# A change to a kernel

A Trainium2 kernel in Tile for eight cores. Each change is traced through the code before it is run; then its result is given, and at the end why.

## The inputs

From the reference program:

~~~python
D_MODEL = 1024
BATCH = 1
SEQ = 512
DEPTH = 2
CHUNK = 64
Q_BLOCK = 128
EPS = 1e-6
GLA_WIDTH = D_MODEL // 2
GLA_HEADS = 4
GLA_DK = GLA_WIDTH // 2 // GLA_HEADS
GLA_DV = GLA_WIDTH // GLA_HEADS
GLA_RANK = 16
GLA_TAU = 16.0
DIFF_WIDTH = D_MODEL - GLA_WIDTH
DIFF_HEADS = 4
DIFF_DH = DIFF_WIDTH // DIFF_HEADS // 2
DIFF_DV = 2 * DIFF_DH
D_FF = ((8 * D_MODEL // 3 + 127) // 128) * 128
CONV_W = 3
IN_SPLITS = (GLA_HEADS * GLA_DK, GLA_HEADS * GLA_DK, GLA_WIDTH, GLA_WIDTH, GLA_RANK,
             2 * DIFF_HEADS * DIFF_DH, 2 * DIFF_HEADS * DIFF_DH, DIFF_HEADS * DIFF_DV)
IN_COLS = sum(IN_SPLITS)
kernel_name = "hybrid_gla_diffattn_convffn_chunk_causal"
_drawn_inputs = setup_float32
def setup_float32(seed: int = 0) -> dict:
    key = jax.random.key(0)
    ks = jax.random.split(key, 20)
    f32 = jnp.float32
    nrm = lambda k, shape, s: jax.random.normal(k, shape, f32) * s
    res_scale = (2 * DEPTH) ** -0.5
    return {
        "x": jax.random.normal(ks[0], (BATCH, SEQ, D_MODEL), f32),
        "norm1_g": 1.0 + nrm(ks[1], (DEPTH, D_MODEL), 0.02),
        "w_in": nrm(ks[2], (DEPTH, D_MODEL, IN_COLS), D_MODEL ** -0.5),
        "gla_w_gk_up": nrm(ks[3], (DEPTH, GLA_RANK, GLA_HEADS * GLA_DK), GLA_RANK ** -0.5),
        "gla_b_gk": nrm(ks[4], (DEPTH, GLA_HEADS * GLA_DK), 0.1),
        "gla_norm_g": 1.0 + nrm(ks[5], (DEPTH, GLA_DV), 0.02),
        "diff_q_norm_g": 1.0 + nrm(ks[6], (DEPTH, DIFF_DH), 0.02),
        "diff_k_norm_g": 1.0 + nrm(ks[7], (DEPTH, DIFF_DH), 0.02),
        "diff_lam_q1": nrm(ks[8], (DEPTH, DIFF_DH), 0.1),
        "diff_lam_k1": nrm(ks[9], (DEPTH, DIFF_DH), 0.1),
        "diff_lam_q2": nrm(ks[10], (DEPTH, DIFF_DH), 0.1),
        "diff_lam_k2": nrm(ks[11], (DEPTH, DIFF_DH), 0.1),
        "diff_sub_g": 1.0 + nrm(ks[12], (DEPTH, DIFF_DV), 0.02),
        "w_out": nrm(ks[13], (DEPTH, D_MODEL, D_MODEL), D_MODEL ** -0.5 * res_scale),
        "norm2_g": 1.0 + nrm(ks[14], (DEPTH, D_MODEL), 0.02),
        "ffn_w_up": nrm(ks[15], (DEPTH, D_MODEL, 2 * D_FF), D_MODEL ** -0.5),
        "ffn_conv_w": nrm(ks[16], (DEPTH, CONV_W, 2 * D_FF), CONV_W ** -0.5),
        "ffn_conv_b": nrm(ks[17], (DEPTH, 2 * D_FF), 0.02),
        "ffn_w_down": nrm(ks[18], (DEPTH, D_FF, D_MODEL), D_FF ** -0.5 * res_scale),
    }
def setup_float32(seed=0):
    import zlib
    import numpy as np
    out = dict(_drawn_inputs(seed))
    spreads = {}
    factors = {'norm1_g': 3.041,
     'gla_b_gk': 4.268,
     'gla_norm_g': 8.0,
     'diff_q_norm_g': 7.536,
     'diff_k_norm_g': 7.431,
     'diff_lam_q1': 4.458,
     'diff_lam_q2': 3.177,
     'diff_lam_k2': 4.015,
     'diff_sub_g': 21.966,
     'norm2_g': 4.877,
     'ffn_conv_b': 4.993}
    for name, (base, spread) in spreads.items():
        noise = np.random.default_rng([zlib.crc32(name.encode()), seed]).standard_normal(out[name].shape)
        drawn = base * np.exp(spread * noise) if base else spread * noise
        out[name] = __import__('jax').numpy.asarray(drawn.astype(out[name].dtype))
    for name, factor in factors.items():
        out[name] = (out[name] * factor).astype(out[name].dtype)
    return out
def setup_inputs():
    return {k: jnp.asarray(v).astype(jnp.bfloat16) for k, v in setup_float32(0).items()}
~~~

## The kernel

This version passes the check below. Parts that the changes do not touch are left out, as marked.

~~~python
import math
import numpy as np
import concourse.bass as bass
from concourse import mybir
from concourse.masks import make_identity
BF = mybir.dt.bfloat16
F16 = mybir.dt.float16
F32 = mybir.dt.float32
F32R = mybir.dt.float32r
OP = mybir.AluOpType
AF = mybir.ActivationFunctionType
AX = mybir.AxisListType
CORES = ("core_a", "core_b", "hbm")
XS = 16.0
EPS = 1e-6
NEG = -1e30
T = 256
NB = (8, 8, 6)
def input_shard_spec():
    return {
        "x": (None, None, CORES),
        "norm1_g": (None, CORES),
        "norm2_g": (None, CORES),
        "w_out": (None, None, CORES),
        "ffn_w_down": (None, None, CORES),
    }
def kernel(tc, ins, outs):
    nc = tc.nc
    out = outs[0]
    pid = nc.partition_id()
# ... lines 31 to 33 left out
    with ExitStack() as st:
        const = st.enter_context(tc.sbuf_pool(name="const", bufs=1))
        wts = st.enter_context(tc.sbuf_pool(name="wts", bufs=1))
        rx = st.enter_context(tc.sbuf_pool(name="rx", bufs=1))
        wk = st.enter_context(tc.sbuf_pool(name="wk", bufs=2))
# ... lines 39 to 42 left out
        def psA(shape, dt=F32):
            return pA.tile(shape, dt, name="psA", tag="A")
        def psB(shape, dt=F32):
            return pB.tile(shape, dt, name="psB", tag="B")
        K = tc.keep_in_program_order
        xin = const.tile([128, 4, 128], BF, name="xin")
        nc.sync.dma_start(out=xin[:], in_=ins["x"][0].rearrange("(p t) f -> p t f", t=4))
        rowsA = const.tile([4, 128], BF, name="rowsA")
        nc.scalar.dma_start(out=rowsA[0:2, :], in_=ins["norm1_g"][:, :])
        nc.scalar.dma_start(out=rowsA[2:4, :], in_=ins["norm2_g"][:, :])
        w0 = wts.tile([128, 8, 400], BF, name="win0")
        nc.scalar.dma_start(out=w0[:, :, 256:272], in_=ins["w_in"][0][:, 1536:1552].rearrange("(k p) n -> p k n", p=128))
        lamv = const.tile([1, 4, 128], BF, name="lamv")
# ... lines 56 to 65 left out
        c32 = const.tile([128, 130], F32, name="c32")
        wsrc = const.tile([128, 512], BF, name="wsrc")
        nc.vector.memset(wsrc[:], 1.0)
        idb = const.tile([128, 128], BF, name="idb")
        make_identity(nc, idb[:])
        def warm(n):
            pw = psB([128, 512])
            for _ in range(n):
                K(nc.tensor.matmul(pw[:], wsrc[:, 0:128], wsrc[:], start=True, stop=True))
        def dep(later, earlier, sync=False):
            tc.add_manual_dep(later.ins, earlier.ins.name, mybir.DependencyInfo(
                mybir.DependencyClass.Sync if sync else mybir.DependencyClass.NoSync,
                mybir.DependencyReason.DATA), reason="order")
        def load_win(l, after=None):
            w = w0 if l == 0 else wts.tile([128, 8, 400], BF, name=f"win{l}")
# ... lines 81 to 94 left out
        def load_rest(l, after):
            wu = wts.tile([128, 8, 704], BF, name=f"wu{l}")
# ... lines 97 to 102 left out
            wo = wts.tile([128, 8, 128], BF, name=f"wo{l}")
# ... lines 104 to 106 left out
            for i in range(3):
                t = wts.tile([128, NB[i], 128], BF, name=f"wd{l}{i}")
# ... lines 109 to 116 left out
        rowsB = const.tile([8, 128], BF, name="rowsB")
        rowsC = const.tile([16, 352], BF, name="rowsC")
        wgk = const.tile([17, 2, 64], BF, name="wgk")
        def load_small():
            nc.sync.dma_start(out=rowsB[0:2, :], in_=ins["gla_norm_g"][:, :])
            nc.sync.dma_start(out=rowsB[2:4, :], in_=ins["diff_sub_g"][:, :])
            for r, nm in ((4, "diff_q_norm_g"), (6, "diff_k_norm_g")):
                nc.sync.dma_start(out=rowsB[r:r + 2, :].rearrange("p (j d) -> p j d", j=2),
                                  in_=ins[nm][:, :].unsqueeze(1).to_broadcast([2, 2, 64]))
            nc.sync.dma_start(out=c32[:], in_=ctab[:, :])
            nc.sync.dma_start(out=wgk[0:16, :, :],
# ... lines 128 to 131 left out
            cbv = ins["ffn_conv_b"][:, :].rearrange("l (h n) -> (l h) n", h=2)
            nc.sync.dma_start(out=rowsC[0:12, :], in_=cwv[:, bass.ds(pid * 352, 352)])
            nc.sync.dma_start(out=rowsC[12:16, :], in_=cbv[:, bass.ds(pid * 352, 352)])
        eps = const.tile([128, 1], F32, name="eps")
        nc.vector.memset(eps[:], EPS)
        ln16 = const.tile([128, 1], F32, name="ln16")
        nc.vector.memset(ln16[:], math.log(XS))
        zero = const.tile([128, 1], F32, name="zero")
        nc.vector.memset(zero[:], 0.0)
        one = const.tile([128, 1], F32, name="one")
        nc.vector.memset(one[:], 1.0)
        onesq = wsrc[:, 0:128]
        onesb = wsrc[:, 0:1]
        ones8 = const.tile([8, 128], F32, name="ones8")
        nc.vector.memset(ones8[:], 1.0)
        ones8r = const.tile([8, 128], F32R, name="ones8r")
        nc.vector.tensor_copy(ones8r[:], ones8[:])
        dum = const.tile([1, 8], F32, name="dum")
        id32t = const.tile([128, 128], F32, name="id32")
        nc.gpsimd.tensor_copy(id32t[:], idb[:])
        id32 = id32t[:]
        id16t = const.tile([128, 128], F16, name="id16")
        nc.gpsimd.tensor_copy(id16t[:], idb[:])
        id16 = id16t[:]
        cst16 = const.tile([128, 130], F16, name="cst16")
        tri = cst16[:, 0:128]
        ind = cst16[:, 128:130]
        mrow = const.tile([128, 128], BF, name="mrow")
        nc.gpsimd.memset(mrow[:], 0.0)
        nc.gpsimd.memset(mrow[:, 0:64], NEG)
        lowT = [const.tile([17, T], F16, name=f"lowT{f}") for f in range(2)]
        for f in range(2):
            nc.gpsimd.memset(lowT[f][:], 1.0)
        zS = const.tile([64, 128], F32, name="zS")
        nc.gpsimd.memset(zS[:], 0.0)
        urs = [[const.tile([128, 2 + 512], F16, name=f"ur{hv}{i}") for i in range(3)] for hv in range(2)]
        for hv in range(2):
            for i in range(3):
                nc.gpsimd.memset(urs[hv][i][:, 0:2], 0.0)
        colA = const.tile([128, 4], F32, name="colA")
        g1 = [colA[:, l:l + 1] for l in range(2)]
        g2 = [colA[:, 2 + l:3 + l] for l in range(2)]
        linit = [0.8 - 0.6 * math.exp(-0.3 * l) for l in range(2)]
        colB = const.tile([128, 56], F32, name="colB")
        gqk = const.tile([128, 2], F32, name="gqk")
        subg = const.tile([128, 2], F32, name="subg")
        nlam = const.tile([128, 2], F32, name="nlam")
        glag = [colB[:, l:l + 1] for l in range(2)]
        def prep_rows():
            pt = psB([128, 8], BF)
            K(nc.tensor.transpose(pt[:], rowsB[:], idb[0:8, 0:8]))
            return pt
        def prep_cols(pt):
            K(nc.vector.tensor_copy(colB[:, 0:8], pt[:]))
        def prep_diff():
            K(nc.vector.tensor_tensor(out=gqk[:], in0=colB[:, 4:6], in1=colB[:, 6:8], op=OP.mult))
            K(nc.vector.tensor_scalar(out=gqk[:], in0=gqk[:], scalar1=0.125, scalar2=None, op0=OP.mult))
            for l in range(2):
                K(nc.vector.tensor_scalar(out=subg[:, l:l + 1], in0=colB[:, 2 + l:3 + l], scalar1=1.0 - linit[l],
                                          scalar2=None, op0=OP.mult))
        def prep_conv():
            pt = psB([128, 48], BF)
            for i in range(3):
                n = 16 * NB[i]
                K(nc.tensor.transpose(pt[0:n, 16 * i:16 + 16 * i], rowsC[:, 128 * i:128 * i + n], idb[0:16, 0:16]))
            nc.vector.tensor_copy(colB[:, 8:40], pt[:, 0:32])
            nc.vector.tensor_copy(colB[0:96, 40:56], pt[0:96, 32:48])
        lp = const.tile([1, 2, 128], F32, name="lp")
        le = const.tile([1, 4], F32, name="le")
        nl1 = const.tile([1, 2], F32, name="nl1")
        def prep_lam_early(gate):
            for k in range(2):
                dep(nc.vector.tensor_tensor(out=lp[:, k, :], in0=lamv[:, 2 * k, :], in1=lamv[:, 2 * k + 1, :],
                                            op=OP.mult), gate)
            ls = const.tile([1, 4], F32, name="ls")
            nc.vector.tensor_reduce(out=ls[:], in_=lp[:].rearrange("p k (l d) -> p (k l) d", l=2), axis=AX.X, op=OP.add)
            nc.scalar.activation(out=le[:], in_=ls[:], func=AF.Exp)
            for l in range(2):
                nc.vector.tensor_scalar(out=nl1[:, l:l + 1], in0=le[:, 2 + l:3 + l], scalar1=le[:, l:l + 1],
                                        scalar2=-linit[l], op0=OP.subtract, op1=OP.add)
        def prep_lam():
            pt = psB([128, 2])
            K(nc.tensor.matmul(pt[:], ones8[0:1, :], nl1[:], start=True, stop=True))
            K(nc.vector.tensor_copy(nlam[:], pt[:]))
        def conv_cols(l, hv, i):
            base = 8 + 16 * i
            c = [colB[:, base + l * 6 + j * 2 + hv:base + l * 6 + j * 2 + hv + 1] for j in range(3)]
            return c, colB[:, base + 12 + l * 2 + hv:base + 12 + l * 2 + hv + 1]
        hT = [[rx.tile([128, 8, T], F16, name=f"hT{e}_{f}") for f in range(2)] for e in range(2)] * 2
        ssg = [[rx.tile([8, T], F32R, name=f"ssg{e}_{f}") for f in range(2)] for e in range(4)]
        oT = [[rx.tile([128, 8, T], F16, name=f"oT{f}") for f in range(2)]] * 2
        aT = [[[rx.tile([128, NB[i], T], F16, name=f"aT{f}_{i}") for i in range(3)] for f in range(2)]] * 2
        fin = [rx.tile([128, 2, 8, 128], BF, name=f"fin{f}") for f in range(2)]
# ... lines 225 to 228 left out
        NS = 8 + 8 + 4 + 12 + 4
        cc = st.enter_context(tc.collective(replica_groups=[list(range(8))], shared_outs=every, sems=NS))
        semi = iter(range(NS))
        def gather(dst, src, pat):
            s = cc.sems[next(semi)]
            sz = dict(a=16) if "(a b)" in pat else None
            inc = cc.remote_dma_broadcast_einops(dst, src, remote_sem=s, repeat=pat, sizes=sz)
            trig = cc.last_trigger
            cc.wait_inc(s, inc, acquire=[dst])
            return trig
        xT = [wk.tile([128, T], F32, name=f"xT{f}") for f in range(2)]
        sscopy = []
        def send_ss(e, f, sq):
            ps = psB([1, T])
            K(nc.tensor.matmul(ps[:], onesb, sq[:], start=True, stop=True))
            ss = wk.tile([1, T], F32R, name="ss")
            sscopy.append(nc.vector.tensor_copy(ss[:], ps[:]))
            return gather(ssg[e][f][:], ss[:], "R p f -> S (R p) f")
        def square(x):
            sq = wk.tile([128, T], BF, name="sq")
            nc.scalar.activation(out=sq[:], in_=x[:], func=AF.Square)
            return sq
# ... lines 251 to 258 left out
        for f in range(2):
            nc.vector.tensor_copy(xT[f][:].rearrange("p (q t) -> p t q", t=4), pt[:, :, 64 * f:64 * f + 64])
            xg = wk.tile([128, T], F16, name="xg")
# ... lines 262 to 269 left out
        prep_lam_early(sscopy[-1])
        def rstd(dst, src, n, bias=None):
            nc.scalar.activation(out=dst, in_=src, func=AF.Ln, scale=1.0 / n, bias=eps[0:dst.shape[0], :])
            return nc.scalar.activation(out=dst, in_=dst, func=AF.Exp, scale=-0.5,
                                 bias=(bias if bias is not None else zero)[0:dst.shape[0], :])
        def psres(f):
            ps = psA([128, T])
            K(nc.tensor.matmul(ps[:], id32, xT[f][:], start=True, stop=False))
            return ps
        def residual(e, f, ps, gcol):
            xg = wk.tile([128, T], F16, name="xg")
            nc.vector.tensor_scalar(out=xg[:], in0=ps[:], scalar1=gcol, scalar2=None, op0=OP.mult)
            gather(hT[e][f][:], xg[:], "R p f -> S p R f")
            sq = square(ps)
            xn = wk.tile([128, T], F32, name=f"xT{f}")
            nc.vector.tensor_copy(xn[:], ps[:])
            xT[f] = xn
            return sq
        lastsilu = None
        for l in range(2):
            e1, e2 = 2 * l, 2 * l + 1
            w = win[l]
            if l == 0:
                rest[0] = load_rest(0, gate)
            if l == 0:
                win[1] = load_win(1, gate)
            pre = nc.scalar.preload_act_table_set("natural_log_exp_and_others")
            if lastsilu is not None:
                dep(pre, lastsilu)
            opay = [wk.tile([128, T], F16, name=f"opay{f}") for f in range(2)]
            rs = [wk.tile([128, 2], F32, name=f"rs{f}") for f in range(2)]
            rl = [wk.tile([128, 2], F32, name=f"rl{f}") for f in range(2)]
            LV = [wk1.tile([128, 2, 144], F16, name=f"LV{f}") for f in range(2)]
            pps = {}
            ptc = None
            def ptile(t):
                f, tt = t // 2, t % 2
                pps[t] = psA([128, 400])
                for k in range(8):
                    K(nc.tensor.matmul(pps[t][:], hT[e1][f][:, k, tt * 128:tt * 128 + 128], w[:, k, :],
                                       start=k == 0, stop=k == 7))
            def psum_ss(f):
                pss = psB([128, 2, 2])
                for t2 in range(2):
                    K(nc.tensor.matmul(pss[:, t2, :], ssg[e1][f][:, t2 * 128:t2 * 128 + 128], ones8r[:, 0:2],
                                       start=True, stop=True))
                return pss
            def rs_act(f, pss):
                a_ = K(nc.scalar.activation(out=rl[f][:], in_=pss[:, :, 0], func=AF.Ln, scale=1.0 / 1024, bias=eps[:]))
                K(nc.scalar.activation(out=rs[f][:], in_=rl[f][:], func=AF.Exp, scale=-0.5, bias=ln16[:]))
                return a_
            def head():
                ptile(0)
                dep(rs_act(0, psum_ss(0)), pre)
                ptile(1)
            if l == 1:
                gate = send_ss(2, 1, sqn[1])
                rest[1] = load_rest(1, gate)
            wo, wu, wd = rest[l]
            with tc.If(pid < 4) as arm:
                A32 = [wk1.tile([128, 2, 256], F32, name=f"A32{f}") for f in range(2)]
                rc = [wk1.tile([128, 2, 128], F32, name=f"rc{f}") for f in range(2)]
                q16 = [wk1.tile([128, 2, 64], F16, name=f"q16{f}") for f in range(2)]
                qT = [wk1.tile([64, 2, 128], F16, name=f"qT{f}") for f in range(2)]
                az = [wk1.tile([128, 128], F32, name=f"az{f}") for f in range(2)]
                la = [wk1.tile([128, 128], F16, name=f"la{f}") for f in range(2)]
                es = [wk1.tile([128, 2, 64], F32, name=f"es{f}") for f in range(2)]
                dec = [wk1.tile([64, 4], F32, name=f"dec{f}") for f in range(2)]
                kd = [wk1.tile([128, 2, 64], F16, name=f"kd{f}") for f in range(2)]
                sr = [wk1.tile([128, 2, 128], F32, name=f"sr{f}") for f in range(2)]
                Sall = wk1.tile([64, 8, 128], F32, name="Sall")
                S16s = [wk1.tile([64, 2, 128], F16, name=f"S16{i}") for i in range(4)]
                zp, sfp, tdp, pof, kvc = {}, {}, {}, {}, {}
                def evac(t):
                    f, tt = t // 2, t % 2
                    K(nc.vector.tensor_scalar(out=A32[f][:, tt, :], in0=pps[t][:, 0:256], scalar1=rs[f][:, tt:tt + 1],
                                              scalar2=None, op0=OP.mult))
                    K(nc.scalar.activation(out=LV[f][:, tt, :], in_=pps[t][:, 256:400], func=AF.Copy,
                                           scale=rs[f][:, tt:tt + 1]))
                def pool_rq(f):
                    r_ = nc.gpsimd.tensor_scalar(out=rc[f][:], in0=A32[f][:, :, 128:256], scalar1=-40.0, scalar2=None,
                                                 op0=OP.max)
                    dep(r_, gate)
                    r_ = nc.gpsimd.tensor_scalar(out=q16[f][:], in0=A32[f][:, :, 0:64], scalar1=0.125, scalar2=1.0,
                                                 op0=OP.mult, op1=OP.mult)
                    dep(r_, gate)
                def low(f):
                    pl = psB([16, 2, 128], F16)
                    for tt in range(2):
                        K(nc.tensor.transpose(pl[:, tt, :], LV[f][:, tt, 0:16], id16))
                    K(nc.vector.tensor_copy(lowT[f][0:16, :], pl[:].rearrange("p t c -> p (t c)")))
                def zmm(f):
                    zp[f] = psA([128, 2, 64])
                    for tt in range(2):
                        K(nc.tensor.matmul(zp[f][:, tt, :], lowT[f][:, tt * 128:tt * 128 + 128], wgk[:, l, :],
                                           start=True, stop=True))
                def qtr(f):
                    pq = psB([64, 2, 128], F16)
                    for tt in range(2):
                        K(nc.tensor.transpose(pq[:, tt, :], q16[f][:, tt, :], id16))
                    K(nc.vector.tensor_copy(qT[f][:], pq[:]))
                def lsig(f):
                    zf = zp[f][:].rearrange("p t d -> p (t d)")
                    K(nc.scalar.activation(out=az[f][:], in_=zf, func=AF.Abs))
                    K(nc.scalar.activation(out=az[f][:], in_=az[f][:], func=AF.Exp, scale=-1.0))
                    K(nc.scalar.activation(out=az[f][:], in_=az[f][:], func=AF.Ln, bias=one[:]))
                    K(nc.vector.scalar_tensor_tensor(out=la[f][:], in0=zf, scalar=0.0, in1=az[f][:], op0=OP.min,
                                                     op1=OP.subtract))
                def cums(f):
                    sfp[f] = psA([128, 128])
                    K(nc.tensor.matmul(sfp[f][:], tri, la[f][:], start=True, stop=True))
                    tdp[f] = psB([64, 4])
                    for tt in range(2):
                        K(nc.tensor.matmul(tdp[f][:, 2 * tt:2 * tt + 2], la[f][:, tt * 64:tt * 64 + 64], ind,
                                           start=True, stop=True))
                    K(nc.scalar.activation(out=es[f][:].rearrange("p t d -> p (t d)"), in_=sfp[f][:], func=AF.Exp))
                    K(nc.scalar.activation(out=dec[f][:], in_=tdp[f][:], func=AF.Exp))
                def kdec(f):
                    K(nc.vector.tensor_tensor(out=kd[f][:], in0=A32[f][:, :, 64:128], in1=es[f][:], op=OP.mult))
                def kvmm(f):
                    kvc[f] = [psA([64, 2, 128]) for c in range(2)]
                    for tt in range(2):
                        for c in range(2):
                            K(nc.tensor.matmul(kvc[f][c][:, tt, :], kd[f][64 * c:64 * c + 64, tt, :],
                                               LV[f][64 * c:64 * c + 64, tt, 16:144], start=True, stop=True))
                    pof[f] = psA([128, 2, 128])
                def r1(f):
                    K(nc.scalar.activation(out=rc[f][:], in_=rc[f][:], func=AF.Exp, scale=-1.0))
                def r2(f):
                    K(nc.scalar.activation(out=rc[f][:], in_=rc[f][:], func=AF.Ln, bias=one[:]))
                    K(nc.scalar.activation(out=rc[f][:], in_=rc[f][:], func=AF.Exp, scale=-1.0))
                    nc.gpsimd.tensor_tensor(out=sr[f][:], in0=rc[f][:], in1=A32[f][:, :, 128:256], op=OP.mult)
                osq = [wk.tile([128, 2, 128], F32, name="osqg") for f in range(2)]
                oss = [wk.tile([128, 2], F32, name="oss") for f in range(2)]
                def step(t):
                    for n in (2 * t, 2 * t + 1):
                        K(nc.vector.scalar_tensor_tensor(out=Sall[:, n, :], in0=zS[:] if n == 0 else Sall[:, n - 1, :],
                                                         scalar=dec[n // 4][:, n % 4:n % 4 + 1],
                                                         in1=kvc[n // 4][n % 2][:, n // 2 % 2, :],
                                                         op0=OP.mult, op1=OP.add))
                    K(nc.scalar.activation(out=S16s[t][:], in_=Sall[:, 2 * t:2 * t + 2, :], func=AF.Copy))
                    for c in range(2):
                        K(nc.tensor.matmul(pof[t // 2][64 * c:64 * c + 64, t % 2, :], qT[t // 2][:, t % 2, 64 * c:64 * c + 64],
                                           S16s[t][:, c, :], start=True, stop=True))
                def fin_a(f):
                    K(nc.scalar.activation(out=osq[f][:], in_=pof[f][:], func=AF.Square))
                def fin_b(f):
                    K(nc.vector.tensor_reduce(out=oss[f][:], in_=osq[f][:], axis=AX.X, op=OP.add))
                    K(nc.scalar.activation(out=oss[f][:], in_=oss[f][:], func=AF.Ln, scale=1.0 / 128, bias=eps[:]))
                    K(nc.scalar.activation(out=oss[f][:], in_=oss[f][:], func=AF.Exp, scale=-0.5, bias=zero[:]))
                def fin_c(f):
                    on = wk.tile([128, 2, 128], F16, name="on")
                    pt = psB([128, 2, 128], F16)
                    for tt in range(2):
                        K(nc.vector.scalar_tensor_tensor(out=on[:, tt, :], in0=pof[f][:, tt, :],
                                                         scalar=oss[f][:, tt:tt + 1], in1=sr[f][:, tt, :],
                                                         op0=OP.mult, op1=OP.mult))
                        K(nc.tensor.transpose(pt[:, tt, :], on[:, tt, :], id16))
                    K(nc.vector.tensor_scalar(out=opay[f][:], in0=pt[:].rearrange("p t c -> p (t c)"),
                                              scalar1=glag[l], scalar2=None, op0=OP.mult))
                head()
                evac(0)
                evac(1)
                ptile(2)
                pss1 = psum_ss(1)
                pool_rq(0)
                if l == 0:
                    prep_cols(prep_rows())
                    dep(nc.gpsimd.tensor_copy(cst16[:], c32[:]), gate)
                low(0)
                r1(0)
                ptile(3)
                rs_act(1, pss1)
                qtr(0)
                zmm(0)
                evac(2)
                lsig(0)
                evac(3)
                pool_rq(1)
                cums(0)
                kdec(0)
                low(1)
                r2(0)
                kvmm(0)
                zmm(1)
                qtr(1)
                lsig(1)
                step(0)
                cums(1)
                kdec(1)
                step(1)
                fin_a(0)
                kvmm(1)
                r1(1)
                fin_b(0)
                step(2)
                r2(1)
                step(3)
                fin_c(0)
                fin_a(1)
                fin_b(1)
                fin_c(1)
            with arm.Else():
                qT32 = [wk1.tile([128, 128], F32, name=f"qT32{t}") for t in range(4)]
                kT32 = [wk1.tile([128, 128], F32, name=f"kT32{t}") for t in range(4)]
                lrs = [wk1.tile([128, 2], F32, name=f"lrs{f}") for f in range(2)]
                sqt, s4, qks, pqs = {}, {}, {}, {}
                pof = []
                sv = {}
                def lnrs(f):
                    K(nc.vector.tensor_scalar(out=lrs[f][:], in0=rl[f][:], scalar1=-0.5, scalar2=math.log(XS),
                                              op0=OP.mult, op1=OP.add))
                def sqv(t):
                    f, tt = t // 2, t % 2
                    sqt[t] = wk.tile([128, 4, 64], F32, name="qksq")
                    s4[t] = wk.tile([128, 4], F32, name="s4")
                    K(nc.scalar.activation(out=sqt[t][:].rearrange("p g d -> p (g d)"), in_=pps[t][:, 0:256],
                                           func=AF.Square, scale=rs[f][:, tt:tt + 1]))
                    K(nc.scalar.activation(out=LV[f][:, tt, 16:144], in_=pps[t][:, 272:400], func=AF.Copy,
                                           scale=rs[f][:, tt:tt + 1]))
                    K(nc.vector.tensor_reduce(out=s4[t][:], in_=sqt[t][:], axis=AX.X, op=OP.add))
                def qkm(t):
                    f, tt = t // 2, t % 2
                    K(nc.scalar.activation(out=s4[t][:], in_=s4[t][:], func=AF.Ln, scale=1.0 / 64, bias=eps[:]))
                    K(nc.scalar.activation(out=s4[t][:], in_=s4[t][:], func=AF.Exp, scale=-0.5,
                                           bias=lrs[f][:, tt:tt + 1]))
                    qks[t] = wk.tile([128, 2, 128], F32, name="qk")
                    K(nc.vector.tensor_tensor(out=qks[t][:].rearrange("p c (j d) -> p (c j) d", d=64),
                                              in0=pps[t][:, 0:256].rearrange("p (g d) -> p g d", d=64),
                                              in1=s4[t][:].unsqueeze(2).to_broadcast([128, 4, 64]), op=OP.mult))
                def trans(t):
                    pqs[t] = psB([128, 2, 128])
                    for c in range(2):
                        K(nc.tensor.transpose(pqs[t][:, c, :], qks[t][:, c, :], id32))
                def copies(t):
                    K(nc.scalar.activation(out=qT32[t][:], in_=pqs[t][:, 0, :], func=AF.Copy, scale=gqk[:, l:l + 1]))
                    K(nc.vector.tensor_copy(kT32[t][:], pqs[t][:, 1, :]))
                pt_ = [[wk1.tile([128, (i + 1) * 128], F16, name=f"p{i}{j}") for j in range(2)] for i in range(4)]
                lsum = [wk1.tile([128, 2], F32, name=f"lsum{i}") for i in range(4)]
                nm = [[wk1.tile([128, 1], F32, name=f"nm{i}{j}") for j in range(2)] for i in range(4)]
                dd = [[wk1.tile([128, 128], F16, name=f"d{i}{j}") for j in range(2)] for i in range(4)]
                ats = [wk1.tile([128, (i + 1) * 128], F16, name=f"at{i}") for i in range(3)]
                at3 = [wk1.tile([128, 256], F16, name=f"at3{c}") for c in range(2)]
                ro = [wk.tile([128, T], F32, name="ro") for f in range(2)]
                def scores(i):
                    n = (i + 1) * 128
                    sv[i] = [psA([128, n])[:] for j in range(2)]
                    js = [slice(64 * j, 64 * j + 64) for j in range(2)]
                    for kb in range(i):
                        for j in range(2):
                            K(nc.tensor.matmul(sv[i][j][:, kb * 128:kb * 128 + 128], qT32[i][js[j], :],
                                               kT32[kb][js[j], :], start=True, stop=True))
                    for j in range(2):
                        K(nc.tensor.matmul(sv[i][j][:, n - 128:n - 64], qT32[i][js[j], :], kT32[i][js[j], 0:64],
                                           start=True, stop=True))
                    for j in range(2):
                        K(nc.tensor.matmul(sv[i][j][:, n - 64:n], qT32[i][js[j], :], kT32[i][js[j], 64:128],
                                           start=True, stop=False))
                    for j in range(2):
                        K(nc.tensor.matmul(sv[i][j][:, n - 64:n], mrow[64 * j:64 * j + 1, :],
                                           wsrc[64 * j:64 * j + 1, 0:64], start=False, stop=True))
                def rowmax(i):
                    for j in range(2):
                        K(nc.vector.tensor_reduce(out=nm[i][j][:], in_=sv[i][j], axis=AX.X, op=OP.max, negate=True))
                def expo(i):
                    for j in range(2):
                        K(nc.scalar.activation(out=pt_[i][j][:], in_=sv[i][j], func=AF.Exp, bias=nm[i][j][:],
                                               accum_out=lsum[i][:, j:j + 1]))
                def diags(i):
                    K(nc.vector.reciprocal(out=lsum[i][:], in_=lsum[i][:]))
                    if i < 3:
                        nc.gpsimd.tensor_scalar(out=dd[i][0][:], in0=id16, scalar1=lsum[i][:, 0:1], scalar2=1.0,
                                                op0=OP.mult, op1=OP.mult)
                    else:
                        K(nc.vector.tensor_scalar(out=dd[i][0][:], in0=id16, scalar1=lsum[i][:, 0:1], scalar2=None,
                                                  op0=OP.mult))
                    K(nc.vector.tensor_scalar(out=dd[i][1][:], in0=id16, scalar1=lsum[i][:, 1:2],
                                              scalar2=nlam[:, l:l + 1], op0=OP.mult, op1=OP.mult))
                pas = {}
                def mix(i):
                    pas[i] = [psA([128, 256]) for c in range(2)] if i == 3 else [psA([128, 512])]
                    for kb in range(i + 1):
                        pa, c = (pas[i][kb // 2], kb % 2) if i == 3 else (pas[i][0], kb)
                        for j in range(2):
                            K(nc.tensor.matmul(pa[:, c * 128:c * 128 + 128], pt_[i][j][:, kb * 128:kb * 128 + 128],
                                               dd[i][j][:], start=j == 0, stop=j == 1))
                def evac(i):
                    if i < 3:
                        K(nc.scalar.activation(out=ats[i][:], in_=pas[i][0][:, 0:(i + 1) * 128], func=AF.Copy))
                    else:
                        K(nc.vector.tensor_copy(at3[0][:], pas[3][0][:]))
                        K(nc.scalar.activation(out=at3[1][:], in_=pas[3][1][:], func=AF.Copy))
                def av(i):
                    for kb in range(i + 1):
                        a = at3[kb // 2][:, kb % 2 * 128:kb % 2 * 128 + 128] if i == 3 else \
                            ats[i][:, kb * 128:kb * 128 + 128]
                        K(nc.tensor.matmul(pof[i // 2][:, i % 2, :], LV[kb // 2][:, kb % 2, 16:144], a, start=kb == 0, stop=kb == i))
                osq = [wk.tile([128, T], BF, name="osq") for f in range(2)]
                def fin_a(f):
                    K(nc.scalar.activation(out=osq[f][:], in_=pof[f][:].rearrange("p t c -> p (t c)"), func=AF.Square))
                    pr = psA([128, T])
                    K(nc.tensor.matmul(pr[:], onesq, osq[f][:], start=True, stop=True))
                    return pr
                def fin_b(f, pr):
                    K(nc.scalar.activation(out=ro[f][:], in_=pr[:], func=AF.Ln, scale=1.0 / 128, bias=eps[:]))
                    K(nc.scalar.activation(out=ro[f][:], in_=ro[f][:], func=AF.Exp, scale=-0.5, bias=zero[:]))
                    K(nc.vector.scalar_tensor_tensor(out=opay[f][:], in0=pof[f][:].rearrange("p t c -> p (t c)"), scalar=subg[:, l:l + 1],
                                                     in1=ro[f][:], op0=OP.mult, op1=OP.mult))
                head()
                lnrs(0)
                sqv(0)
                qkm(0)
                sqv(1)
                qkm(1)
                ptile(2)
                pss1 = psum_ss(1)
                if l == 0:
                    prep_cols(prep_rows())
                    prep_diff()
                trans(0)
                copies(0)
                trans(1)
                rs_act(1, pss1)
                lnrs(1)
                ptile(3)
                sqv(2)
                copies(1)
                scores(0)
                qkm(2)
                sqv(3)
                trans(2)
                rowmax(0)
                scores(1)
                qkm(3)
                copies(2)
                trans(3)
                expo(0)
                copies(3)
                if l == 0:
                    prep_lam()
                rowmax(1)
                pof += [psB([128, 2, 128]) for f in range(2)]
                scores(2)
                expo(1)
                diags(0)
                rowmax(2)
                mix(0)
                scores(3)
                evac(0)
                expo(2)
                diags(1)
                av(0)
                mix(1)
                rowmax(3)
                evac(1)
                av(1)
                expo(3)
                diags(2)
                mix(2)
                pr0 = fin_a(0)
                evac(2)
                diags(3)
                av(2)
                mix(3)
                fin_b(0, pr0)
                evac(3)
                av(3)
                fin_b(1, fin_a(1))
            for f in range(2):
                gather(oT[l][f][:], opay[f][:], "R (a b) f -> S (R a) b f")
            def wout(f, ps):
                for k in range(8):
                    K(nc.tensor.matmul(ps[:], wo[:, k, :], oT[l][f][:, k, :], start=False, stop=k == 7))
                return residual(e2, f, ps, g2[l])
            pr = psres(0)
            sq0 = wout(0, pr)
            pr = psres(1)
            send_ss(e2, 0, sq0)
            if l == 0:
                prep_conv()
            sq1 = wout(1, pr)
            warm(3)
            ur = [[urs[hv][i] for i in range(3)] for hv in range(2)]
            rsbs = [None, None]
            def rstd_x2(f):
                ps = psB([128, T])
                K(nc.tensor.matmul(ps[:], ones8r[:], ssg[e2][f][:], start=True, stop=True))
                rsb = wk.tile([128, T], F32, name=f"rsb{f}")
                r = rstd(rsb[:], ps[:], 1024, ln16)
                rsbs[f] = rsb
                return r
            lastr = None
            for f in range(2):
                for i in range(3):
                    M = 16 * NB[i]
                    pss = []
                    for hv in range(2):
                        ps = psA([128, T])
                        for k in range(8):
                            K(nc.tensor.matmul(ps[0:M, :], wu[:, k, hv * 352 + 128 * i:hv * 352 + 128 * i + M],
                                               hT[e2][f][:, k, :], start=k == 0, stop=k == 7))
                        pss.append(ps)
                        if f == 0 and i == 0 and hv == 0:
                            send_ss(e2, 1, sq1)
                            rstd_x2(0)
                    if f == 0 and i == 0:
                        lastr = rstd_x2(1)
                    ys = []
                    for hv in range(2):
                        ps = pss[hv]
                        u = ur[hv][i]
                        b0 = 2 + f * T
                        cw, cb = conv_cols(l, hv, i)
                        nc.vector.tensor_tensor(out=u[0:M, b0:b0 + T], in0=ps[0:M, :], in1=rsbs[f][0:M, :], op=OP.mult)
                        y = wf.tile([128, T], F16, name=f"y{hv}")
                        nc.scalar.activation(out=y[0:M, :], in_=u[0:M, b0:b0 + T], func=AF.Identity, scale=cw[2][0:M],
                                             bias=cb[0:M])
                        t1 = wf.tile([128, T], F16, name=f"t1{hv}")
                        nc.scalar.activation(out=t1[0:M, :], in_=u[0:M, b0 - 1:b0 - 1 + T], func=AF.Copy,
                                             scale=cw[1][0:M])
                        y2 = wf.tile([128, T], F16, name=f"y2{hv}")
                        nc.vector.tensor_scalar(out=y2[0:M, :], in0=u[0:M, b0 - 2:b0 - 2 + T], scalar1=cw[0][0:M],
                                                scalar2=None, op0=OP.mult)
                        nc.vector.tensor_tensor(out=y2[0:M, :], in0=y2[0:M, :], in1=y[0:M, :], op=OP.add)
                        nc.vector.tensor_tensor(out=y2[0:M, :], in0=y2[0:M, :], in1=t1[0:M, :], op=OP.add)
                        if hv == 0:
                            sg = wf.tile([128, T], F16, name="sg")
                            lastsilu = nc.scalar.activation(out=sg[0:M, :], in_=y2[0:M, :], func=AF.Silu)
                            dep(lastsilu, lastr)
                            ys.append(sg)
                        else:
                            ys.append(y2)
                    ap = wk.tile([128, T], F16, name=f"ap{i}")
                    nc.vector.tensor_tensor(out=ap[0:M, :], in0=ys[0][0:M, :], in1=ys[1][0:M, :], op=OP.mult)
                    gather(aT[l][f][i][:], ap[0:M, :], "R (a b) f -> S (R a) b f")
            if l == 0:
                sqn = [None, None]
                for f in range(2):
                    ps = psres(f)
                    for t in range(22):
                        i, b = (t // 8, t % 8)
                        if f == 1 and t == 16:
                            send_ss(2, 0, sqn[0])
                        K(nc.tensor.matmul(ps[:], wd[i][:, b, :], aT[l][f][i][:, b, :], start=False, stop=t == 21))
                    sqn[f] = residual(2, f, ps, g1[1])
            else:
                def down(f, tt, ps, ks):
                    for t in ks:
                        i, b = (t // 8, t % 8)
                        K(nc.tensor.matmul(ps[:], aT[l][f][i][:, b, tt * 128:tt * 128 + 128], wd[i][:, b, :],
                                           start=False, stop=t == 21))
                def store(f, tt, ps):
                    fo = wf.tile([128, 128], BF, name="fo")
                    nc.vector.tensor_copy(fo[:], ps[:])
                    gather(fin[f][:, tt, :, :], fo[:], "R p f -> S p R f")
                    t0 = f * T + tt * 128
                    nc.sync.dma_start(out=out[0, t0:t0 + 128, :], in_=fin[f][:, tt, :, :].rearrange("p r c -> p (r c)"))
# ... lines 727 to 741 left out
~~~

## The check

Each version is built for the chip and then run in the instruction-level simulator with its race detector on. The run must end, and the outputs must be finite and agree with the reference within bounds. A version can fail by a data race, a semaphore race, a deadlock, NaN or inf, wrong values, a read of memory that it has not written, or a refusal by the build. The simulator fills memory that was never written with NaN and refuses most reads of bytes that still belong to an earlier tile. Tile gives a tile its slot at its first write; tiles of one tag take their slots in the order in which the code first writes them, while other ready work may be reordered; a deadlock over slots is found when the kernel is built.

## Change 1, to the kernel above

~~~diff
--- before.py
+++ after.py
@@ -146,7 +146,12 @@
         nc.vector.memset(ones8[:], 1.0)
         ones8r = const.tile([8, 128], F32R, name="ones8r")
         nc.vector.tensor_copy(ones8r[:], ones8[:])
-        dum = const.tile([1, 8], F32, name="dum")
+        mhalf = const.tile([128, 1], F32, name="mhalf")
+        nc.vector.memset(mhalf[:], -0.5)
+        on32 = const.tile([128, 128], F32, name="on32")
+        nc.vector.memset(on32[:], 1.0)
+        on32r = const.tile([128, 128], F32R, name="on32r")
+        nc.vector.tensor_copy(on32r[:], on32[:])
         id32t = const.tile([128, 128], F32, name="id32")
         nc.gpsimd.tensor_copy(id32t[:], idb[:])
         id32 = id32t[:]
@@ -308,10 +313,10 @@
                 for k in range(8):
                     K(nc.tensor.matmul(pps[t][:], hT[e1][f][:, k, tt * 128:tt * 128 + 128], w[:, k, :],
                                        start=k == 0, stop=k == 7))
-            def psum_ss(f):
+            def psum_ss(f, e):
                 pss = psB([128, 2, 2])
                 for t2 in range(2):
-                    K(nc.tensor.matmul(pss[:, t2, :], ssg[e1][f][:, t2 * 128:t2 * 128 + 128], ones8r[:, 0:2],
+                    K(nc.tensor.matmul(pss[:, t2, :], ssg[e][f][:, t2 * 128:t2 * 128 + 128], ones8r[:, 0:2],
                                        start=True, stop=True))
                 return pss
             def rs_act(f, pss):
@@ -320,7 +325,7 @@
                 return a_
             def head():
                 ptile(0)
-                dep(rs_act(0, psum_ss(0)), pre)
+                dep(rs_act(0, psum_ss(0, e1)), pre)
                 ptile(1)
             if l == 1:
                 gate = send_ss(2, 1, sqn[1])
@@ -347,11 +352,11 @@
                     K(nc.scalar.activation(out=LV[f][:, tt, :], in_=pps[t][:, 256:400], func=AF.Copy,
                                            scale=rs[f][:, tt:tt + 1]))
                 def pool_rq(f):
+                    r_ = nc.gpsimd.tensor_scalar(out=q16[f][:], in0=A32[f][:, :, 0:64], scalar1=0.125, scalar2=1.0,
+                                                 op0=OP.mult, op1=OP.mult)
+                    dep(r_, gate)
                     r_ = nc.gpsimd.tensor_scalar(out=rc[f][:], in0=A32[f][:, :, 128:256], scalar1=-40.0, scalar2=None,
                                                  op0=OP.max)
-                    dep(r_, gate)
-                    r_ = nc.gpsimd.tensor_scalar(out=q16[f][:], in0=A32[f][:, :, 0:64], scalar1=0.125, scalar2=1.0,
-                                                 op0=OP.mult, op1=OP.mult)
                     dep(r_, gate)
                 def low(f):
                     pl = psB([16, 2, 128], F16)
@@ -431,42 +436,42 @@
                 evac(0)
                 evac(1)
                 ptile(2)
-                pss1 = psum_ss(1)
+                pss1 = psum_ss(1, e1)
                 pool_rq(0)
                 if l == 0:
                     prep_cols(prep_rows())
                     dep(nc.gpsimd.tensor_copy(cst16[:], c32[:]), gate)
                 low(0)
-                r1(0)
-                ptile(3)
-                rs_act(1, pss1)
                 qtr(0)
                 zmm(0)
+                rs_act(1, pss1)
+                ptile(3)
+                lsig(0)
                 evac(2)
-                lsig(0)
+                cums(0)
+                kdec(0)
                 evac(3)
                 pool_rq(1)
-                cums(0)
-                kdec(0)
+                kvmm(0)
+                r1(0)
                 low(1)
-                r2(0)
-                kvmm(0)
                 zmm(1)
+                step(0)
                 qtr(1)
                 lsig(1)
-                step(0)
+                step(1)
                 cums(1)
                 kdec(1)
-                step(1)
+                r2(0)
                 fin_a(0)
                 kvmm(1)
-                r1(1)
                 fin_b(0)
                 step(2)
+                r1(1)
+                fin_c(0)
+                step(3)
+                fin_a(1)
                 r2(1)
-                step(3)
-                fin_c(0)
-                fin_a(1)
                 fin_b(1)
                 fin_c(1)
             with arm.Else():
@@ -582,73 +587,74 @@
                 sqv(1)
                 qkm(1)
                 ptile(2)
-                pss1 = psum_ss(1)
+                pss1 = psum_ss(1, e1)
                 if l == 0:
                     prep_cols(prep_rows())
                     prep_diff()
                 trans(0)
                 copies(0)
                 trans(1)
+                copies(1)
                 rs_act(1, pss1)
                 lnrs(1)
                 ptile(3)
+                scores(0)
                 sqv(2)
-                copies(1)
-                scores(0)
+                rowmax(0)
+                expo(0)
+                scores(1)
                 qkm(2)
-                sqv(3)
+                diags(0)
+                rowmax(1)
+                expo(1)
                 trans(2)
-                rowmax(0)
-                scores(1)
-                qkm(3)
                 copies(2)
-                trans(3)
-                expo(0)
-                copies(3)
                 if l == 0:
                     prep_lam()
-                rowmax(1)
-                pof += [psB([128, 2, 128]) for f in range(2)]
+                sqv(3)
+                mix(0)
+                evac(0)
+                qkm(3)
+                diags(1)
+                mix(1)
+                evac(1)
+                trans(3)
+                copies(3)
+                pof.append(psB([128, 2, 128]))
+                av(0)
+                av(1)
+                pr0 = fin_a(0)
                 scores(2)
-                expo(1)
-                diags(0)
+                fin_b(0, pr0)
+                scores(3)
                 rowmax(2)
-                mix(0)
-                scores(3)
-                evac(0)
                 expo(2)
-                diags(1)
-                av(0)
-                mix(1)
                 rowmax(3)
-                evac(1)
-                av(1)
+                diags(2)
                 expo(3)
-                diags(2)
                 mix(2)
-                pr0 = fin_a(0)
                 evac(2)
                 diags(3)
-                av(2)
                 mix(3)
-                fin_b(0, pr0)
                 evac(3)
-                av(3)
-                fin_b(1, fin_a(1))
-            for f in range(2):
-                gather(oT[l][f][:], opay[f][:], "R (a b) f -> S (R a) b f")
+            gather(oT[l][0][:], opay[0][:], "R (a b) f -> S (R a) b f")
+            if l == 0:
+                prep_conv()
             def wout(f, ps):
                 for k in range(8):
                     K(nc.tensor.matmul(ps[:], wo[:, k, :], oT[l][f][:, k, :], start=False, stop=k == 7))
                 return residual(e2, f, ps, g2[l])
             pr = psres(0)
             sq0 = wout(0, pr)
+            with tc.If(pid >= 4):
+                pof.append(psB([128, 2, 128]))
+                av(2)
+                av(3)
+            send_ss(e2, 0, sq0)
             pr = psres(1)
-            send_ss(e2, 0, sq0)
-            if l == 0:
-                prep_conv()
-            sq1 = wout(1, pr)
-            warm(3)
+            with tc.If(pid >= 4):
+                fin_b(1, fin_a(1))
+            gather(oT[l][1][:], opay[1][:], "R (a b) f -> S (R a) b f")
             ur = [[urs[hv][i] for i in range(3)] for hv in range(2)]
             rsbs = [None, None]
             def rstd_x2(f):
@@ -658,7 +664,22 @@
                 r = rstd(rsb[:], ps[:], 1024, ln16)
                 rsbs[f] = rsb
                 return r
-            lastr = None
+            def rstd_pow(f, trig):
+                pss = psum_ss(f, e2)
+                v = wk.tile([128, 2], F32, name="rsv")
+                nc.vector.tensor_scalar(out=v[:], in0=pss[:, :, 0], scalar1=1.0 / (1024 * XS * XS),
+                                        scalar2=EPS / (XS * XS), op0=OP.mult, op1=OP.add)
+                r = wk.tile([128, 2], F32, name="rsr")
+                dep(nc.gpsimd.tensor_tensor(out=r[:], in0=v[:], in1=mhalf[:].to_broadcast([128, 2]), op=OP.pow), trig)
+                ps = psB([128, T])
+                for t in range(2):
+                    dg = wk.tile([128, 128], F32R, name=f"rdg{t}")
+                    nc.vector.tensor_scalar(out=dg[:], in0=id32, scalar1=r[:, t:t + 1], scalar2=None, op0=OP.mult)
+                    K(nc.tensor.matmul(ps[:, t * 128:t * 128 + 128], on32r[:], dg[:], start=True, stop=True))
+                rsb = wk.tile([128, T], F32, name=f"rsb{f}")
+                nc.vector.tensor_copy(rsb[:], ps[:])
+                rsbs[f] = rsb
+            lastr = rstd_x2(0)
             for f in range(2):
                 for i in range(3):
                     M = 16 * NB[i]
@@ -669,11 +690,10 @@
                             K(nc.tensor.matmul(ps[0:M, :], wu[:, k, hv * 352 + 128 * i:hv * 352 + 128 * i + M],
                                                hT[e2][f][:, k, :], start=k == 0, stop=k == 7))
                         pss.append(ps)
-                        if f == 0 and i == 0 and hv == 0:
-                            send_ss(e2, 1, sq1)
-                            rstd_x2(0)
                     if f == 0 and i == 0:
-                        lastr = rstd_x2(1)
+                        sq1 = wout(1, pr)
+                    if f == 0 and i == 1:
+                        send_ss(e2, 1, sq1)
                     ys = []
                     for hv in range(2):
                         ps = pss[hv]
@@ -701,7 +721,9 @@
                             ys.append(y2)
                     ap = wk.tile([128, T], F16, name=f"ap{i}")
                     nc.vector.tensor_tensor(out=ap[0:M, :], in0=ys[0][0:M, :], in1=ys[1][0:M, :], op=OP.mult)
-                    gather(aT[l][f][i][:], ap[0:M, :], "R (a b) f -> S (R a) b f")
+                    trig = gather(aT[l][f][i][:], ap[0:M, :], "R (a b) f -> S (R a) b f")
+                    if f == 0 and i == 2:
+                        rstd_pow(1, trig)
             if l == 0:
                 sqn = [None, None]
                 for f in range(2):
~~~

### Trace

1. Hunks in order.
- Constants: `dum` goes; `mhalf` [128,1], `on32`, and `on32r` (F32R, [128,128]) are added, all written by Vector.
- `psum_ss` takes `e`; `head()` passes `e1`.
- `pool_rq`: the `q16` and `rc` operations swap.
- GLA call list: `r1`, `r2`, `ptile(3)`, `rs_act`, `step`, `fin_*` move; tag A order changes.
- Attention call list: `scores`, `expo`, `diags`, `mix`, `evac` for 0 and 1 come earlier; `pof` is built in two appends; `av(2)`, `av(3)` and the last `fin_*` leave the arm.
- Tail: the two `oT` gathers separate; two `tc.If(pid >= 4)` blocks are added; `prep_conv` moves; `warm(3)` goes.
- `rstd_pow` is new (tags `rsv`, `rsr`, `rdg0`, `rdg1`, `rsb1`, two tag B tiles); `rstd_x2(0)` comes before the FFN loop.
- FFN loop: `wout(1, pr)` moves inside and `send_ss(e2, 1, sq1)` moves to i = 1; the gather's trigger is kept.

2. Constants. Does anyone still read `dum`? No printed line names it after its declaration. `mhalf` is written by `memset(mhalf[:], -0.5)` and `on32r` by `tensor_copy(on32r[:], on32[:])`, both long before `rstd_pow`. These close.

3. `psum_ss(f, e)`. Every printed call supplies two arguments: `psum_ss(0, e1)`, `psum_ss(1, e1)` in both arms, and `psum_ss(f, e2)`. The tile [128,2,2] fp32 takes 16 bytes per partition of one bank. Each matmul in it starts and stops at once, so no open group is disturbed.

4. GLA arm, producers. `lsig(0)` reads `zp[0]`, from `zmm(0)` after `low(0)`. `cums(0)` needs `cst16`, filled from `c32` before `low(0)`. `kdec(0)` reads `A32[0]` and `es[0]`, both earlier. `kvmm(0)` reads LV[0], filled by `evac(0)` and `evac(1)`. `step(0)` needs `dec[0]`, `kvc[0]` and `qT[0]`; all precede it. `evac(2)` scales by `rs[1]`, written by `rs_act(1, pss1)` ahead of it. `r2(0)` precedes `fin_c(0)` and `r2(1)` precedes `fin_c(1)`, so `sr` exists in both. For `step(2)`, `dec[1]` and `kvc[1]` come from `cums(1)` and `kvmm(1)`, which stand above it. This list is sound as to data.

5. GLA arm, tag A slots. Could the order wedge? After `kvmm(0)` three tiles are held (two `kvc[0]`, `pof[0]`); `zmm(1)` makes four, and `lsig(1)` frees it. `cums(1)` then adds one, freed by its Exp. `step(1)` frees `kvc[0]`, so at `kvmm(1)` `pof[0]` plus three gives four. The old attention list had `pps[3]`, two of `sv[0]` and two of `sv[1]` all allocated before `expo(0)`, a peak of five in tag A. Four fits within that.

6. Attention arm, first trips. Order now: `copies(1)`, `rs_act(1)`, `lnrs(1)`, `ptile(3)`, `scores(0)`, `sqv(2)`, `rowmax(0)`, `expo(0)`, `scores(1)`, `qkm(2)`, `diags(0)`, `rowmax(1)`, `expo(1)`, `trans(2)`, `copies(2)`, then `if l == 0: prep_lam()`. `scores(0)` reads `qT32[0]` and `kT32[0]` from `copies(0)`; `scores(1)` reads index 1 from `copies(1)`. `gqk` comes from `prep_diff()` before `copies(0)`. For these operands the order holds.

7. `diags(0)` at l = 0. It reads `lsum[0]`, accumulated by `expo(0)`, and `id16`. Its last line is `K(nc.vector.tensor_scalar(out=dd[i][1][:], ... scalar1=lsum[i][:, 1:2], scalar2=nlam[:, l:l + 1], ...))`. Who writes `nlam`? The declaration `nlam = const.tile([128, 2], F32, name="nlam")` gives no data. The sole printed writer is inside `prep_lam`: `K(nc.vector.tensor_copy(nlam[:], pt[:]))`. `prep_lam_early` writes only `lp`, `ls`, `le` and `nl1`. The sole printed call of `prep_lam` is the one in step 6, after `copies(2)`.

8. Can the schedule put the copy first anyway? Both instructions are on Vector and wrapped in `K`, which keeps program order, and `diags(0)` is traced first. Dependencies are taken from access history, so a read traced before any write gets no edge to that later write; the later write is ordered after the read. Before the change `prep_lam()` stood above `expo(1)` and `diags(0)`, which covered the read. The new list moves `diags(0)` above it. On cores 4 to 7, at l = 0, `nlam[:, 0:1]` is therefore read when nothing has written it. That is certain on every schedule. At l = 1 `nlam` has its value.

9. What would follow if that read went on? `dd[0][1]` would take NaN, `mix(0)` would multiply by it, and the result would spread through `av(0)` to `opay[0]`. The unwritten read itself comes first.

10. Attention tag A. `scores(1)` holds `pps[2]`, `pps[3]` and two `sv[1]`; `sv[0]` is freed by `expo(0)`, which comes earlier. Later, `mix(0)` and `mix(1)` each take one tile, freed by `evac`. `fin_a(0)` takes one, freed by `fin_b(0, pr0)` before `scores(3)`, where `sv[2]` and `sv[3]` make four. No circle of waits appears within five.

11. Moved tail. Do names resolve? After the arms, `pof`, `fin_a`, `fin_b` and `av` are the Else definitions, since Python traces that arm last. `pof.append` gives index 1 before `av(2)` uses `pof[2 // 2]`. `ats[2]` and `at3` are filled by `evac(2)` and `evac(3)` on cores 4 to 7, the same cores as `pid >= 4`. `opay[1]` is written by `fin_c(1)` on the others and by `fin_b(1, ...)` here, both before its gather.

12. `pr = psres(1)` stays open across `fin_a(1)` and two FFN tiles, four tag A tiles in all. Its accumulation finishes in `sq1 = wout(1, pr)`; other banks are used between, so its written bits stand.

13. `rstd_pow(1, trig)`. `send_ss(e2, 1, sq1)` is issued at i = 1 and `rstd_pow` follows i = 2, so `ssg[e2][1]` has a producer. Arithmetic: v = (ss/1024 + EPS)/XS², and the power -0.5 gives XS/sqrt(ss/1024 + EPS), matching `ln16`. The pow on GpSimd reads `v` and `mhalf`, both SBUF. The ones-by-diagonal matmul gives column t the value `r[t]` on every partition, and `rsbs[1]` is set before f = 1. The Trainium skill does not say whether `pow` is offered on GpSimd.

14. Semaphore count: per layer still two `oT`, six `aT` and the same `send_ss` and residual gathers, so `NS` stays matched. `prep_conv` still precedes `conv_cols`.

15. Weighing. The `nlam` read in `diags(0)` at layer 0 is certain and comes early on cores 4 to 7; no slot circle or semaphore mismatch stands before it. NaN downstream would only be its consequence. The forecast is a refused read of memory that was never written.

Verdict before the run: it reads memory that it has not written, or goes out of bounds (chance of passing: 3 in 100).

### Result

The version read memory that it had not written, or went out of bounds.

~~~text
concourse.bass_interp.WorkerFailure: Worker process crashed during simulation: 5 (exit code 1), 6 (exit code 1), 7 (exit code 1), 8 (exit code 1)
Worker 5 raised RuntimeError: Attempt to read data for sbuf tensor nlam_201 (id: 42) accessed memory that's uninitialized
(The other workers' errors are in this exception's `raised`, and on stderr.)
~~~

## Trying a fix

Step 7 found it: the tensor `nlam_201` that worker 5 reads is the `nlam` taken by `diags(0)` at layer 0, ahead of `prep_lam()`. Workers 5 to 8 plausibly are cores 4 to 7. The repair must put that write before `diags(0)`; no other printed constant is read early.

~~~diff
--- before.py
+++ after.py
@@ -605,4 +605,6 @@
                 scores(1)
                 qkm(2)
+                if l == 0:
+                    prep_lam()
                 diags(0)
                 rowmax(1)
@@ -610,6 +612,4 @@
                 trans(2)
                 copies(2)
-                if l == 0:
-                    prep_lam()
                 sqv(3)
                 mix(0)
~~~

`nlam` is now written before its first reader on every attention core, and its source `nl1` is computed before the arms. The small tag B tile comes after `copies(1)` has released the transposes and before `trans(2)`, so it adds no tile and no circle of waits. The run never got past this read, so the split tail or the GpSimd `pow` in `rstd_pow` could hide a second fault; the traced operands and counts there look sound. Chance of passing: 77 in 100.

The patched version passed the check.

The run confirms the patch: with `prep_lam()` ahead of `diags(0)` the whole check passes, so the split tail and the `pow` in `rstd_pow` hid no fault that it detects. The patched version was not run on a chip. The patch cures the fault and keeps change 1. It gives up only the later place of `prep_lam()`, whose matmul and copy now precede `diags(0)`, `expo(1)` and `trans(2)` in program order.

## Why change 1 failed

The rule that decides the case is write before the first read. It follows from the code's order: an access traced before any write to its tile gets no dependency on a later one, and `K` on one engine keeps the two as written. Before change 1 the call list alone protected the read, with `prep_lam()` ahead of `diags(0)`. A chip would be harmed too: it would scale by whatever bytes lay there (not run).

The trace in hindsight. The forecast of the failing run was right, and by the right cause. Steps 7 and 8 decided it: they asked who writes `nlam`, found one writer and one call, and placed both accesses on Vector in program order.

Step 5 is false in part, without bearing on the verdict. It counts `pof` as held from `kvmm`, but a tile gets its slot at its first write, and `pof[0]` is first written in `step(0)` and `pof[1]` in `step(2)`. Two tiles are therefore held after `kvmm(0)`, three after `zmm(1)` and four in `step(0)`; three are held after `kvmm(1)` and four in `step(2)`. The peak of four stands.

The tag A pool's size is in left-out lines, so the bound of five was an inference from the old list. The failing run reached simulation, so the build had found no slot deadlock and had accepted `pow` on GpSimd. The patched version then passed with the moved tail and `rstd_pow` as change 1 wrote them, which agrees with what steps 11 to 14 conclude about the later parts.

To carry over. When calls in a hand-ordered list are moved, check that every tile a moved call reads, here `nlam` in `diags`, is still written by a call traced earlier, and that no reader of a tile it writes now stands ahead of that tile's first write. Take most care where the writer runs only at layer 0.
